# A change to a kernel

A Trainium2 kernel in raw Bass. Each change is traced through the code before it is run; then its result is given, and at the end why.

## The inputs

From the reference program:

~~~python
D_MODEL = 2048
BATCH = 1
SEQ = 256
DEPTH = 1
GRID_W = 64
CTX_LEN = 256
EPS = 1e-6
N_MOD = 6
D_MIX = D_MODEL
D_FOURIER = D_MIX // 2
N_FOURIER_GROUPS = 4
FOURIER_GROUP = D_FOURIER // N_FOURIER_GROUPS
D_SSM = D_MIX - D_FOURIER
SSM_HEAD_DIM = 64
SSM_HEADS = D_SSM // SSM_HEAD_DIM
SSM_GROUPS = 2
SSM_STATE = 128
SSM_CONV = 3
SSM_CHUNK = 128
D_BC = SSM_GROUPS * SSM_STATE
D_XBC = D_SSM + 2 * D_BC
OFF_Z = D_FOURIER
OFF_XBC = OFF_Z + D_SSM
OFF_DT = OFF_XBC + D_XBC
D_IN_PROJ = OFF_DT + 2 * SSM_HEADS
PEER_HEADS = 8
PEER_TOPK = 16
PEER_N_KEYS = 128
PEER_EXPERTS = PEER_N_KEYS * PEER_N_KEYS
PEER_KEY_DIM = 128
PEER_HALF = PEER_KEY_DIM // 2
PEER_TOKEN_BLOCK = 128
kernel_name = 'fourier_ssd_peer_hybrid_dit'
~~~

The reference program's inputs, by name, type and shape:

~~~text
x: float32 [1, 256, 2048]
c: float32 [1, 2048]
ctx: float32 [1, 256, 2048]
c_ctx: float32 [2048]
w_mod: float32 [1, 2048, 12288]
b_mod: float32 [1, 12288]
g_pre_mix: float32 [1, 2048]
g_post_mix: float32 [1, 2048]
g_pre_ffn: float32 [1, 2048]
g_post_ffn: float32 [1, 2048]
w_in: float32 [1, 2048, 3616]
w_fmix: float32 [1, 4, 256, 256]
conv_w: float32 [1, 3, 1536]
conv_b: float32 [1, 1536]
dt_bias_f: float32 [1, 16]
dt_bias_b: float32 [1, 16]
a_log_f: float32 [1, 16]
a_log_b: float32 [1, 16]
d_skip_f: float32 [1, 16]
d_skip_b: float32 [1, 16]
ssm_norm_w: float32 [1, 1024]
w_out: float32 [1, 2048, 2048]
w_query: float32 [1, 2048, 1024]
sub_keys_1: float32 [1, 8, 128, 64]
sub_keys_2: float32 [1, 8, 128, 64]
expert_u: float32 [1, 16384, 2048]
expert_v: float32 [1, 16384, 2048]
~~~

## The kernel

This version passes the check below. Parts that the changes do not touch are left out, as marked.

~~~python
from contextlib import ExitStack
import concourse.bass as bass
from concourse import mybir
F32 = mybir.dt.float32
U32 = mybir.dt.uint32
ALU = mybir.AluOpType
ACT = mybir.ActivationFunctionType
AX = mybir.AxisListType
P = 128
D = 2048
KT = D // P
NQ = 512
EPS = 1e-6
HEADS, HD = 16, 64
OFF_XBC, OFF_DT = 2048, 3584
XBLK, BBLK, NBLK = 8, 10, 12
GROUPS = 4
NF = 129
PH = 8
TOPK = 16
NKEYS = 128
UNITS = 2 * PH
GR = 4
NU = 8
EARLY = 5
# ... lines 26 to 44 stand in the diff
C_C, C_CTX, C_BMOD, C_GPM, C_GQM, C_GPF, C_GQF, C_CW, C_CB, C_NW = 0, 16, 32, 128, 144, 160, 176, 192, 228, 240
NCOL = 248
K_ID, K_ONE, K_TU, K_TL, K_MF, K_MB = range(6)
NCST = 6
KIB = 256
RING = ([("in", OFF_XBC + n * NQ) for n in range(3)]
# ... lines 51 to 59 left out
PIECES = 4
# ... lines 61 to 63 left out
LATE = 5
# ... lines 65 to 71 left out
KEYS_AFTER, PAIRS_AFTER = 1, 5
FIRST_KEYS_AFTER, FIRST_PAIRS_AFTER, FIRST_WEIGHTS_AFTER = 4, 9, 3
WEIGHTS_AFTER = 15
# ... lines 75 to 86 stand in the diff
        PS = ctx.enter_context(nc.psum_tensor("PS", [P, 8, NQ], F32))
        def sem(name):
            return ctx.enter_context(nc.semaphore(name))
        def at(kib, words):
            assert int(kib * KIB) + words <= 207 * KIB
            return arena[:, int(kib * KIB):int(kib * KIB) + words]
# ... lines 93 to 96 left out
        xrow = [at(64 + 8 * t, D) for t in range(2)]
# ... lines 98 to 117 left out
        BT = at(156, 1024).rearrange("p (g t) -> p g t", g=2)
# ... lines 119 to 124 left out
        Grow = [at(96, D), at(104, D), at(170, D), at(80, D)]
        h2T = [at(80 + 8 * t, D).rearrange("p (k t) -> p k t", k=KT) for t in range(2)]
        keys = at(152, 2048).rearrange("p (h n) -> p h n", h=PH)
        qT = at(162, 2048).rearrange("p (h t) -> p h t", h=PH)
# ... lines 129 to 143 stand in the diff
        misc = at(187.5, 896)
        temp = at(191, 16 * KIB)
        modrow = [temp[:, 512 * i:512 * i + 512] for i in range(2)]
# ... lines 147 to 154 left out
        rows_dram = nc.dram_tensor("tail_rows", (64, P), F32, kind="Internal").ap()
        cum_dram = nc.dram_tensor("cum_rows", (P, P), F32, kind="Internal").ap()
# ... lines 157 to 160 left out
        used = [0]
        def small(n, space=misc, dtype=F32):
            a = used[0]
            used[0] += n
            assert used[0] <= 896
            return space.bitcast(dtype)[:, a:a + n] if dtype != F32 else space[:, a:a + n]
        cols = small(NCOL)
# ... lines 168 to 171 left out
        ssq, rstd = small(4), small(4)
        gsq, grs = small(4), small(4)
        ysq, yss = small(8), small(2)
        xsq, fsq, fss = small(2), small(8), small(2)
        warm = small(1)
# ... lines 177 to 184 stand in the diff
        exu = exv.bitcast(U32)
# ... lines 186 to 194 stand in the diff
        def per_head(v, d, t):
            return dth(v)[:, d, t, :].unsqueeze(2).to_broadcast([P, HEADS, HD])
# ... lines 197 to 231 left out
        dram_out, grow_in = sem("dram_out"), sem("grow_in")
        x1_ready, h2_ready = [sem(n) for n in (
            "x1_ready", "h2_ready")]
# ... lines 235 to 244 stand in the diff
        nmax_ready, eexp_ready, idx_ready, gate_ready = sem("nmax_ready"), sem("eexp_ready"), sem("idx_ready"), sem("gate_ready")
        u_used, v_used, coef_ready = sem("u_used"), sem("v_used"), sem("coef_ready")
        gelu_ready, coef_done, route_step = [sem(n) for n in (
            "gelu_ready", "coef_done", "route_step")]
        tailc_ready, dtpart_ready = sem("tailc_ready"), sem("dtpart_ready")
        fsq_ready, out_ready, out_done = [sem(n) for n in (
            "fsq_ready", "out_ready", "out_done")]
        block = ctx.enter_context(nc.Block())
        def chain(eng, order):
            count = [0]
            def step(ins):
                count[0] += 1
                ins.then_inc(order, 1)
                eng.wait_ge(order, count[0])
# ... lines 259 to 261 left out
        def _(sp):
            wide = {"in": w_in, "out": w_out, "query": w_query}
            def ring_load(j):
# ... lines 265 to 275 left out
                name, c0 = RING[j]
                src = wide[name].rearrange("(k p) n -> p k n", p=P)[:, :, c0:c0 + NQ]
                for i in range(PIECES):
                    part = slice(i * KT // PIECES, (i + 1) * KT // PIECES)
                    sp.dma_start(wring[j % 2][:, part], src[:, part]).then_inc(ring_in[j % 2], 16)
            def first_piece(i):
                part = slice(i * KT // PIECES, (i + 1) * KT // PIECES)
                src = w_in.rearrange("(k p) n -> p k n", p=P)[:, part, OFF_XBC:OFF_XBC + NQ]
                sp.dma_start(wring[R_XBC][:, part], src).then_inc(piece_in[i], 16)
            def chunk_load(c):
# ... lines 286 to 290 left out
                c0 = D + c * NQ if c < 4 else (c - 4) * NQ
# ... lines 292 to 311 left out
            def decay_load(i):
                c, d = divmod(i, 2)
                r0 = 64 * d + HEADS * c
                src = cum_dram[r0:r0 + HEADS, :].rearrange("h l -> (h l)").unsqueeze(0).to_broadcast([P, HEADS * P])
# ... lines 316 to 320 left out
            def grow_load(v):
                src = rows_dram[KT * v:KT * v + KT, :].rearrange("k p -> (k p)").unsqueeze(0).to_broadcast([P, D])
# ... lines 323 to 339 left out
            sp.dma_start(dft, dft_in).then_inc(late_in, 16)
# ... lines 341 to 348 left out
            for t in range(2):
                sp.dma_start(xrow[t], x[t * P:(t + 1) * P, :]).then_inc(row_in[t], 16)
# ... lines 351 to 355 left out
            sp.wait_ge(keys_zero, 1)
            sp.dma_start(keys[0:64, :, 0:NKEYS], k1t).then_inc(keys_in, 16)
# ... lines 358 to 387 stand in the diff
            for i in range(2):
                for s in range(2):
# ... lines 390 to 392 left out
            def tail_load(s, half, k, slots=tail_slot):
                src = w_mod[k * P:(k + 1) * P, half * 1024 + 4096:half * 1024 + 5120]
                nc.gpsimd.dma_start(slots[s], src).then_inc(tail_in[s], 16)
# ... lines 396 to 447 left out
                pool.wait_ge(tail_used, 6 * KT if n < LATE else 6 * KT + n - LATE + 1)
                tail_load(n % LATE, 6 + n // KT, n % KT, tail_late)
# ... lines 450 to 458 stand in the diff
                if n < U_EARLY:
                    if n == EARLY - 1:
                        pool.wait_ge(h2_ready, 2)
                    if n >= EARLY:
                        pool.wait_ge(u_used, n - EARLY + 1)
                    gather(expert_u, early[n % EARLY], early_in[n % EARLY], n)
                    return
                if n == U_EARLY:
                    pool.wait_ge(q_ps, UNITS)
                if n >= U_EARLY + NU:
                    pool.wait_ge(u_used, n - NU + 1)
# ... lines 470 to 508 stand in the diff
            A = nc.scalar.activation
            act.wait_ge(small_in, 16 * N_SMALL)
            A(s2[:, :, 0], cols[:, C_C:C_C + KT], ACT.Silu).then_inc(s2_ready, 1)
            A(s2[:, :, 1], cols[:, C_CTX:C_CTX + KT], ACT.Silu).then_inc(s2_ready, 1)
            for t in range(4):
# ... lines 514 to 516 left out
                A(square_out, (xrow + ctxrow)[t], ACT.Square, accum_out=ssq[:, t:t + 1]).then_inc(ssq_ready, 1)
                act.wait_ge(var_ready, t + 1)
                A(rstd[:, t:t + 1], rstd[:, t:t + 1], ACT.Sqrt).then_inc(std_ready, 1)
            def hT_out(t):
                for q in range(4):
                    act.wait_ge(xt_ps, 4 * t + q + 1)
                    A(hT[:, t // 2, 4 * q:4 * q + 4, (t % 2) * P:(t % 2 + 1) * P],
                      PS[:, 4 + q, :].rearrange("p (k t) -> p k t", k=4), ACT.Copy).then_inc(ht_evac, 1)
# ... lines 525 to 690 left out
            def softmax_exp(u):
                p = u % 2
                act.wait_ge(nmax_ready, u + 1)
                A(eexp[p], tops[p], ACT.Exp, bias=nmax[:, p:p + 1], accum_out=esum[:, p:p + 1]).then_inc(eexp_ready, 1)
            h2T_out(0)
            for u in range(UNITS):
                t, h = divmod(u, PH)
                act.wait_ge(q_ps, u + 1)
                A(qT[:, h, t * P:(t + 1) * P], PS[:, 4 + u % 2, 0:P], ACT.Copy).then_inc(q_evac, 1)
# ... lines 700 to 707 left out
            scores_out(UNITS - 1)
            softmax_exp(1)
            def slots_out(blk):
# ... lines 711 to 721 stand in the diff
                    act.wait_ge(g_ps, b - 1)
                o = oh2[b % 2]
                for i in range(BATCH):
                    ins = A(o[:, i, :], iota128, ACT.Abs, bias=eT[:, 1, b * BATCH + i:b * BATCH + i + 1])
                step(ins)
# ... lines 727 to 729 left out
                ins.then_inc(oh2_ready, 1)
            def g_out(b):
                blk, t = divmod(b * BATCH, P)
                act.wait_ge(g_ps, b + 1)
                A(G[blk][:, :, t:t + BATCH], PS[:, 6 + b % 2, :].rearrange("p (t i) -> p i t", t=BATCH), ACT.Copy).then_inc(g_evac, 1)
            def diagonal(m):
                if m >= DIAGS:
                    act.wait_ge(v_used, m - DIAGS + 1)
                A(diag_slot[m % DIAGS], ident, ACT.Copy, scale=coef[:, m:m + 1]).then_inc(coef_ready, 1)
            def unit(u):
                p = u % BUF
                for g in range(TOPK // GR):
                    act.wait_ge(u_used, u * TOPK + GR * (g + 1))
                    if g == 0:
                        act.wait_ge(gate_ready, u + 1)
                    A(gelu[:, p, GR * g:GR * g + GR], dots[:, p, GR * g:GR * g + GR], ACT.Gelu).then_inc(gelu_ready, 1)
                    act.wait_ge(gelu_ready, u * (TOPK // GR) + g + 1)
                    for j in range(GR * g, GR * g + GR):
                        n = u * TOPK + j
                        A(coef[:, n:n + 1], gelu[:, p, j:j + 1], ACT.Copy, scale=gate[:, p, j:j + 1]).then_inc(coef_done, 1)
                    act.wait_ge(coef_done, u * TOPK + GR * (g + 1))
                    if g == 0 and 1 <= u < UNITS - 1:
                        softmax_exp(u + 1)
                    first = u * TOPK + GR * g
                    for n in range(first, first + GR):
                        for m in V_AT.get(n + 6, []):
                            diagonal(m)
                    for n in range(first, first + GR):
                        if n == T_AT:
                            slots_out(0)
                            coef_out(0)
                        if n == T_MORE:
                            slots_out(1)
                        if n + 4 in G_AT:
# ... lines 764 to 770 stand in the diff
                diagonal(m)
            for b in range(BATCHES):
# ... lines 773 to 794 stand in the diff
            step = chain(dve, dve_order)
            V = nc.vector
            tt, stt, ts = V.tensor_tensor, V.scalar_tensor_tensor, V.tensor_scalar
            step(V.memset(s2pad, 0.0))
            step(V.memset(tails[:, 2 * KT:4 * KT], 0.0))
            dve.wait_ge(s2_ready, 2)
            V.tensor_copy(s2pad[:, :, 0:2], s2).then_inc(s2pad_ready, 1)
            def normalise(t):
                r = rstd[:, t:t + 1]
                dve.wait_ge(ssq_ready, t + 1)
                ts(r, ssq[:, t:t + 1], 1.0 / D, EPS, ALU.mult, ALU.add).then_inc(var_ready, 1)
# ... lines 806 to 809 left out
                ts(xn[t % 2], (xrow + ctxrow)[t], r, None, ALU.mult).then_inc(xn_ready, 1)
# ... lines 811 to 843 left out
            def tail_tiles(n0, n1):
                for n in range(n0, n1):
                    half, k = divmod(n, KT)
                    slot = n % (MORE_TAILS if half < 4 else TAILS)
                    times = n // MORE_TAILS + 1 if half < 4 else 4 * KT // MORE_TAILS + (n - 4 * KT) // TAILS + 1
                    if half >= 6:
                        slot = (n - 6 * KT) % LATE
                        times = 4 * KT // MORE_TAILS + (2 * KT // TAILS if slot < TAILS else 0) + (n - 6 * KT) // LATE + 1
                    dve.wait_ge(tail_in[slot], 16 * times)
                    acc, tile = tail_acc[half], (tail_slot if half < 4 else tail_mid if half < 6 else tail_late)[slot]
# ... lines 854 to 861 left out
            def conv(b):
# ... lines 863 to 866 left out
                src, mid = convin[b % 2], convmid[b % 2][:, 0:ns, :]
# ... lines 868 to 873 left out
            for k in range(KT):
                for s in range(2):
                    ts(hT[:, s, k, :], hT[:, s, k, :], shf[:, k, s:s + 1], None, ALU.add).then_inc(ht_shift, 1)
                if k == KT // 2 - 1:
                    dve.wait_ge(beta_ps, 2)
                    V.tensor_copy(beta, PS[:, 5, 0:P].rearrange("p (b s) -> p b s", b=AHEAD)[:, :, 0:2]).then_inc(beta_ready, 1)
            for b in range(NBLK):
                conv(b)
                if b == DT_AT + 1:
# ... lines 883 to 887 left out
                    stt(dt_abs, dt_raw, -1.0, dt_raw, ALU.mult, ALU.min).then_inc(exp_in, 1)
                    dve.wait_ge(ln_ready, 1)
                    step(stt(dt, dt_raw, 0.0, dt_abs, ALU.max, ALU.add))
                    for d in range(2):
                        ea = rowv[:, 32 + 16 * d:48 + 16 * d].unsqueeze(1).to_broadcast([P, 4, HEADS])
# ... lines 893 to 898 stand in the diff
                tail_tiles(sum(TAIL_QUOTA[:b]), sum(TAIL_QUOTA[:b + 1]))
            def h3(a):
                return a.rearrange("p (h l) -> p h l", h=HEADS)
            def d_make(i):
# ... lines 903 to 907 left out
                stt(h3(E[d]), h3(E[d]), 0.0, mask, ALU.min, ALU.add).then_inc(d_ready, 1)
            def m_make(i):
# ... lines 910 to 913 left out
                for g in range(2):
                    gt = GT[:, g, c, :].unsqueeze(1).to_broadcast([P, 8, P])
                    tt(e4[:, g], e4[:, g], gt, ALU.mult).then_inc(m_ready, 1)
# ... lines 917 to 1049 left out
            go = chain(dve, route_step)
# ... lines 1051 to 1056 left out
            def pick_keys(u):
                dve.wait_ge(sc_evac, u + 1 if u <= 1 else UNITS)
                go(V.tensor_copy(s_cur, scores[u // PH][:, u % PH, :]))
                for a in range(2):
                    top16(v12[:, a, :], i12[:, a, :], s_cur[:, a * NKEYS:(a + 1) * NKEYS], s_cut)
                go(V.tensor_copy(i12f, i12))
                c3 = cand.rearrange("p (a b) -> p a b", a=TOPK)
                go(tt(c3, v12[:, 0, :].unsqueeze(2).to_broadcast([P, TOPK, TOPK]),
                      v12[:, 1, :].unsqueeze(1).to_broadcast([P, TOPK, TOPK]), ALU.add))
            def pick_pairs(u):
                p, top = u % 2, tops[u % 2]
                top16(top, pos, cand, cand_cut)
                ts(nmax[:, p:p + 1], top[:, 0:1], -1.0, None, ALU.mult).then_inc(nmax_ready, 1)
                go(ts(posh[:, 0, :], pos, 4, None, ALU.logical_shift_right))
                go(ts(posh[:, 1, :], pos, TOPK - 1, None, ALU.bitwise_and))
                for a in range(2):
                    go(tt(onehot, posh[:, a, :].unsqueeze(2).to_broadcast([P, TOPK, TOPK]),
                          iota16.unsqueeze(1).to_broadcast([P, TOPK, TOPK]), ALU.is_equal))
# ... lines 1075 to 1081 stand in the diff
                go(V.reciprocal(esum[:, p:p + 1], esum[:, p:p + 1]))
                ts(gate[:, u % BUF, :], eexp[p], esum[:, p:p + 1], None, ALU.mult).then_inc(gate_ready, 1)
                dve.wait_ge(gate_ready, u + 1)
            def dot(n):
                u, j = divmod(n, TOPK)
# ... lines 1087 to 1092 stand in the diff
                    dve.wait_ge(u_in[s], 16 * ((n - U_EARLY) // NU + 1))
                V.tensor_tensor_reduce(out=rows, in0=rows, in1=h2row[u // PH], scale=1.0,
                                       scalar=0.0, op0=ALU.mult, op1=ALU.add,
                                       accum_out=dots[:, u % BUF, j:j + 1]).then_inc(u_used, 1)
            keys_after = {FIRST_KEYS_AFTER: 1} | {TOPK * (r - 1) + KEYS_AFTER: r for r in range(2, UNITS)}
            pairs_after = {FIRST_PAIRS_AFTER: 1} | {TOPK * (r - 1) + PAIRS_AFTER: r for r in range(2, UNITS)}
# ... lines 1099 to 1144 stand in the diff
                if n in keys_after:
                    pick_keys(keys_after[n])
                if n in pairs_after:
# ... lines 1148 to 1166 stand in the diff
            M = nc.tensor.matmul
            def ring_wait(j):
# ... lines 1169 to 1274 left out
            for b in range(AHEAD, NBLK + 2):
# ... lines 1276 to 1294 left out
                if b == DT_AT + 4:
                    pe.wait_ge(cum_ready, 1)
                    nc.tensor.transpose(PS[:, 5, 0:P], cum, ident).then_inc(cum_ps, 1)
                if b == DT_AT + 2:
# ... lines 1299 to 1304 stand in the diff
            def half_chunk(j):
                c, t = divmod(j, 2)
# ... lines 1307 to 1480 left out
            def key_scores(u):
# ... lines 1482 to 1487 left out
                M(PS[:, 6 + u % 2, 0:256], qT[:, h, t * P:(t + 1) * P], keys[:, h, :], start=True, stop=True).then_inc(sc_ps, 1)
            h2_transposes(0)
            for u in range(UNITS):
# ... lines 1491 to 1494 left out
                    key_scores(max(u - 1, 0))
                if u == H2T_AT:
# ... lines 1497 to 1537 stand in the diff
                if n == T_MORE:
                    slot_transposes(1)
                for m in V_AT[n]:
# ... lines 1541 to 1543 left out
            coef_transpose(1)
            for b in range(BATCHES):
# ... lines 1546 to 1553 stand in the diff
def _layout(i):
    import numpy as np
    f = np.float32
    n = np.arange(P)
    upper = (n[:, None] <= n[None, :])
    cst = np.stack([np.eye(P), np.ones((P, P)), upper, upper.T, np.where(upper, 0, MASKED),
# ... lines 1560 to 1563 left out
    dft = waves.reshape(2, P, 3, 256).transpose(1, 0, 2, 3).astype(f)
    conv_w = np.asarray(i["conv_w"][0]).reshape(3, NBLK, P).transpose(2, 1, 0).reshape(P, 3 * NBLK)
    cols = np.concatenate([_columns(i["c"]), _columns(i["c_ctx"]), _columns(i["b_mod"]), _columns(i["g_pre_mix"]),
                           _columns(i["g_post_mix"]), _columns(i["g_pre_ffn"]), _columns(i["g_post_ffn"]),
                           conv_w, _columns(i["conv_b"]), _columns(i["ssm_norm_w"])], axis=1)
    rows = np.concatenate([np.asarray(i[k]).reshape(-1) for k in ("dt_bias_f", "dt_bias_b", "a_log_f", "a_log_b",
# ... lines 1570 to 1580 stand in the diff
    from concourse.bass_utils import run_bass_kernel_spmd
    nc = bacc.Bacc("TRN2", target_bir_lowering=False, num_devices=1)
    arrays, args = {}, []
    for name, a in zip(NAMES, _layout(inputs)):
# ... lines 1585 to 1590 left out
~~~

## The check

Each version is built for the chip and then run in the instruction-level simulator with its race detector on. The run must end, and the outputs must be finite and agree with the reference within bounds. A version can fail by a data race, a semaphore race, a deadlock, NaN or inf, wrong values, a read of memory that it has not written, or a refusal by the build. The simulator fills memory that was never written with NaN and refuses most reads of bytes that still belong to an earlier tile.

## Change 1, to the kernel above

~~~diff
--- before.py
+++ after.py
@@ -26,19 +26,27 @@
 U_EARLY = 20
 BUF = 4
 PARTS = 4
-GC, DC = 1280, 768
+HALF = D // 2
 BLK = PH * TOPK
+DENSE = UNITS - 2
+N_DENSE = DENSE * TOPK
+SLOTS = [BLK, N_DENSE - BLK]
 BATCH = 4
 BATCHES = P // BATCH
-V_SLOTS, V_MORE = 3, 5
-TILES = 5
+V_SLOTS = 4
+TILES = 4
+LAST_TILES = 3
 DIAGS = 5
-V_SPREAD, V_PE = 88, 96
-V_AT = {n: [m for m in range(V_SPREAD) if 28 + 5 * m // 2 == n] for n in range(UNITS * TOPK)}
+V_SPREAD, V_PE = 86, 96
+V_AT = {n: [m for m in range(V_SPREAD) if 28 + 9 * m // 4 == n] for n in range(N_DENSE)}
 G_AT = {146 + 2 * b: b for b in range(BATCHES)}
-T_AT, T_MORE = 140, 238
-V_LATE = {1: [88, 89, 90], 5: [91], 9: [92], 13: [93], 17: [94], 21: [95]}
-GAIN_AT, CLOSE_AT = 200, 250
+T_AT, T_MORE = 140, 214
+V_LATE = {1: [86, 87, 88, 89], 5: [90], 9: [91], 13: [92], 17: [93], 21: [94], 25: [95]}
+ITEMS = [x for i in range(2 * TOPK) for x in (("u", N_DENSE + i), ("pair", V_PE + 2 * i))]
+ITEMS += [x for i in range(2 * TOPK) for x in (("pair", V_PE + 4 * TOPK + 2 * i), ("full", N_DENSE + i))]
+N_RING = 4
+ROWS = [m for kind, i in ITEMS for m in {"u": [], "pair": [i, i + 1], "full": [i]}[kind]]
+GAIN_AT = 200
 TAILS, MORE_TAILS = 4, 8
 MASKED = -1e30
 LOWEST = -3.0e38
@@ -75,12 +83,9 @@
 STATES = [(2, 0), (3, 0), (3, 1), (2, 1), (0, 0), (1, 1)]
 def xbc_bank(b):
     return b if b < AHEAD else 6 if b == AHEAD else b % 2
-def v_place(m):
-    if m < V_PE:
-        return m % V_SLOTS, m // V_SLOTS + 1
-    s = (m - V_PE) % V_MORE
-    return s, (V_PE // V_SLOTS if s < V_SLOTS else 0) + (m - V_PE) // V_MORE + 1
-def build(nc, x, ctx_in, w_mod, w_in, w_fmix, w_out, w_query, k1t, k2t, expert_u, expert_left, expert_right,
+def ring_count(k):
+    return 16 * U_EARLY // EARLY + sum(32 if kind == "pair" else 16 for kind, _ in ITEMS[k % N_RING:k + 1:N_RING])
+def build(nc, x, ctx_in, w_mod, w_in, w_fmix, w_out, w_query, k1t, k2t, expert_u, expert_v,
           cols_in, rows_in, cst_in, dft_in, iota_in, out):
     with ExitStack() as ctx:
         arena = ctx.enter_context(nc.sbuf_tensor("arena", [P, 207 * KIB], F32))
@@ -129,15 +134,20 @@
         scores = [at(k, 2048).rearrange("p (u n) -> p u n", u=PH) for k in (96, 170)]
         uslot = [at(8 * s, D) for s in range(NU)]
         early = [at(k, D) for k in (112, 120, 128, 191, 104)]
-        vslot = [at(k, GC) for k in (152, 157, 191, 144, 162)]
-        tile = [at(k, DC) for k in (196, 175, 149, 204, 167)]
-        acc = [at(k, GC) for k in (170, 199)]
+        vslot = [at(64 + 4 * s, HALF) for s in range(V_SLOTS)]
+        bring = [at(k, D) for k in (152, 64, 72, 199)]
+        tile = [at(k, HALF) for k in (191, 195, 172, 178)]
+        acc = [at(168, HALF), at(160, D)]
         G = [at(k, P * P).rearrange("p (i t) -> p i t", i=P) for k in (80, 0)]
-        oh1, oh2 = [[at(162 + 4 * a + 2 * b, BATCH * P).rearrange("p (t i) -> p t i", t=BATCH) for b in range(2)] for a in range(2)]
+        oh1, oh2 = [[at(160 + 4 * a + 2 * b, BATCH * P).rearrange("p (t i) -> p t i", t=BATCH) for b in range(2)] for a in range(2)]
         eT, coefT = at(180.5, 2 * P).rearrange("p (a t) -> p a t", a=2), at(181.5, P)
-        e_all = [at(k, 2 * BLK) for k in (206, 183)]
+        e_all = [at(k, 2 * BLK) for k in (204.5, 205.5)]
         coef, idx = at(185, 2 * BLK), at(186, 2 * BLK).bitcast(U32)
-        squares, squares_right, grown, grown_last = [at(k, GC) for k in (88, 116)], [at(110 + 3 * b, DC) for b in range(2)], [at(96 + 3 * b, DC) for b in range(2)], at(102, GC)
+        idx_left = at(182.75, N_DENSE).bitcast(U32)
+        x1row = [at(88 + 8 * t, D) for t in range(2)]
+        squares = [at(104 + 4 * b, HALF) for b in range(4)]
+        grown = [at(120 + 8 * b, D) for b in range(2)]
+        x1_dram = nc.dram_tensor("x1_rows", (2 * P, D), F32, kind="Internal").ap()
         dft = at(178, 1536).rearrange("p (b m n) -> p b m n", b=2, m=3)
         diag_slot = [at(178 + 0.5 * s, P) for s in range(DIAGS)]
         cst = at(184, NCST * P).rearrange("p (m n) -> p m n", m=NCST)
@@ -177,8 +187,10 @@
         nmax = small(2)
         esum = small(2)
         beta = small(2 * AHEAD).rearrange("p (b s) -> p b s", s=2)
-        fixed = small(48 + P)
-        iota16, sel32, iota128 = fixed[:, 0:16], fixed[:, 16:48], fixed[:, 48:48 + P]
+        fixed = small(48)
+        iota16, sel32 = fixed[:, 0:16], fixed[:, 16:48]
+        iota128 = small(P)
+        tops, eexp = [[small(TOPK) for _ in range(2)] for _ in range(2)]
         pairs = at(182, 3 * BUF * TOPK).rearrange("p (v b k) -> p v b k", v=3, b=BUF)
         gate, dots, gelu = [pairs[:, i] for i in range(3)]
         exv = ex[:, 1152:1408]
@@ -186,9 +198,8 @@
         v12 = exv[:, 0:32].rearrange("p (a k) -> p a k", a=2)
         i12 = exu[:, 32:64].rearrange("p (a k) -> p a k", a=2)
         i12f = exv[:, 64:96].rearrange("p (a k) -> p a k", a=2)
-        tops, pos = [exv[:, 96:112], exv[:, 224:240]], exu[:, 112:128]
+        pos = exu[:, 112:128]
         posh = exu[:, 128:160].rearrange("p (a k) -> p a k", a=2)
-        eexp = [exv[:, 192:208], exv[:, 208:224]]
         ident, ones = cst[:, K_ID, :], cst[:, K_ONE, :]
         def dth(v):
             return v.rearrange("p (d t h) -> p d t h", d=2, t=4)
@@ -235,10 +246,12 @@
         h2T_ps, h2T_evac, q_ps, q_evac, keys_zero, sc_ps, sc_evac = [sem(n) for n in (
             "h2T_ps", "h2T_evac", "q_ps", "q_evac", "keys_zero", "sc_ps", "sc_evac")]
         u_in = [sem(f"u_in{s}") for s in range(NU)]
-        v_in = [sem(f"v_in{s}") for s in range(V_MORE)]
+        v_in = [sem(f"v_in{s}") for s in range(V_SLOTS)]
+        blk_done = sem("blk_done")
+        right_added = sem("right_added")
         tile_in = [sem(f"tile_in{s}") for s in range(TILES)]
-        slots_ps, slots_evac, oh1_ready, oh2_ready, oh2c_ready = [sem(n) for n in (
-            "slots_ps", "slots_evac", "oh1_ready", "oh2_ready", "oh2c_ready")]
+        slots_ps, slots_evac, oh1_ready, oh2_ready = [sem(n) for n in (
+            "slots_ps", "slots_evac", "oh1_ready", "oh2_ready")]
         g_ps, g_evac, tile_used, row_added = [sem(n) for n in (
             "g_ps", "g_evac", "tile_used", "row_added")]
         early_in = [sem(f"early_in{s}") for s in range(EARLY)]
@@ -358,30 +371,33 @@
             sp.dma_start(keys[64:P, :, NKEYS:2 * NKEYS], k2t).then_inc(keys_in, 16)
             for j in range(R_QUERY, len(RING)):
                 ring_load(j)
+            for t in range(2):
+                sp.wait_ge(x1_ready, t + 1)
+                sp.dma_start(x1_dram[t * P:(t + 1) * P, :], xrow[t]).then_inc(dram_out, 16)
             def tile_load(i):
                 if i == 0:
                     sp.wait_ge(u_used, U_EARLY)
-                elif i == 1:
+                elif i == 2:
                     sp.wait_ge(idx_ready, UNITS)
-                elif i == 2:
-                    sp.wait_ge(u_used, UNITS * TOPK)
                 elif i == 3:
-                    sp.wait_ge(slots_ps, 3)
-                elif i == 4:
                     sp.wait_ge(g_ps, 2 * BATCHES)
-                else:
+                    sp.wait_ge(v_used, V_PE)
+                elif i >= TILES:
                     sp.wait_ge(tile_used, i - TILES + 1)
-                src = expert_right.rearrange("(a b) n -> a b n", b=NKEYS)[:, i, :]
+                src = expert_v.rearrange("(a b) n -> a b n", b=NKEYS)[:, i, HALF:D]
                 sp.dma_start(tile[i % TILES], src).then_inc(tile_in[i % TILES], 16)
             for i in range(NKEYS):
                 tile_load(i)
                 if i == NKEYS // 2:
                     grow_load(3)
+                    sp.wait_ge(dram_out, 80)
+                    for t in range(2):
+                        sp.dma_start(x1row[t], x1_dram[t * P:(t + 1) * P, :]).then_inc(grow_in, 16)
             for i in range(2 * PARTS):
                 t, q = divmod(i, PARTS)
-                part = slice(*((0, NQ), (NQ, 2 * NQ), (2 * NQ, GC), (GC, D))[q])
+                part = slice(q * D // PARTS, (q + 1) * D // PARTS)
                 sp.wait_ge(out_ready, i + 1)
-                sp.dma_start(out[t * P:(t + 1) * P, part], xrow[t][:, part]).then_inc(out_done, 16)
+                sp.dma_start(out[t * P:(t + 1) * P, part], x1row[t][:, part]).then_inc(out_done, 16)
             sp.wait_ge(out_done, 2 * PARTS * 16)
         @block.gpsimd
         def _(pool):
@@ -450,9 +466,10 @@
             pool.wait_ge(tail_used, 8 * KT)
             pool.wait_ge(yt_ps, 2)
             nc.gpsimd.memset(keys, 0.0).then_inc(keys_zero, 1)
-            def gather(table, slot, arrived, n):
-                nc.gpsimd.indirect_dma_start(slot, None, table, bass.IndirectOffsetOnAxis(ap=idx[:, n:n + 1], axis=0),
+            def gather(table, slot, arrived, n, rows=idx):
+                nc.gpsimd.indirect_dma_start(slot, None, table, bass.IndirectOffsetOnAxis(ap=rows[:, n:n + 1], axis=0),
                                              ).then_inc(arrived, 16)
+            expert_half = expert_v.rearrange("e (s n) -> (e s) n", s=2)
             def gather_u(n):
                 if n % TOPK == 0:
                     pool.wait_ge(idx_ready, n // TOPK + 1)
@@ -470,39 +487,58 @@
                 s = (n - U_EARLY) % NU
                 gather(expert_u, uslot[s], u_in[s], n)
             def gather_v(m):
-                s, times = v_place(m)
                 if m == 0:
+                    pool.wait_ge(dram_out, 80)
+                if m >= V_SLOTS:
+                    pool.wait_ge(v_used, m - V_SLOTS + 1)
+                gather(expert_half, vslot[m % V_SLOTS], v_in[m % V_SLOTS], m, idx_left)
+            def item_load(k):
+                kind, i = ITEMS[k]
+                slot, arrived = bring[k % N_RING], early_in[k % N_RING]
+                if k == 0:
                     pool.wait_ge(sc_ps, UNITS)
-                if V_SLOTS <= m < V_PE + V_SLOTS:
-                    pool.wait_ge(v_used, m - V_SLOTS + 1)
-                elif m == V_PE + V_SLOTS:
-                    pool.wait_ge(u_used, UNITS * TOPK)
-                elif m == V_PE + V_SLOTS + 1:
-                    pool.wait_ge(g_ps, 2 * BATCHES)
-                elif m >= V_PE + V_MORE:
-                    pool.wait_ge(row_added, m - V_PE - V_MORE + 1)
-                gather(expert_left, vslot[s], v_in[s], m)
+                elif k in (1, 2):
+                    pool.wait_ge(v_used, V_PE)
+                elif k == 3:
+                    pool.wait_ge(idx_ready, UNITS)
+                if k >= N_RING:
+                    before, j = ITEMS[k - N_RING]
+                    if before == "u":
+                        pool.wait_ge(u_used, j + 1)
+                    else:
+                        pool.wait_ge(row_added, ROWS.index(j + 1 if before == "pair" else j) + 1)
+                if kind == "u" and i % TOPK == 0:
+                    pool.wait_ge(idx_ready, i // TOPK + 1)
+                if kind == "pair":
+                    gather(expert_half, slot[:, 0:HALF], arrived, i, idx_left)
+                    gather(expert_half, slot[:, HALF:D], arrived, i + 1, idx_left)
+                else:
+                    gather(expert_u if kind == "u" else expert_v, slot, arrived, i)
             def first_halves(b):
                 blk, t = divmod(b * BATCH, P)
                 pool.wait_ge(slots_evac, {0: 1, 1: 3}[blk])
+                if b == 0:
+                    pool.wait_ge(sc_ps, UNITS)
                 if b >= 2:
                     pool.wait_ge(g_ps, b - 1)
+                used = slice(0, SLOTS[blk])
                 for i in range(BATCH):
-                    ins = nc.gpsimd.tensor_scalar(oh1[b % 2][:, i, :], iota128, eT[:, 0, t + i:t + i + 1], None, ALU.is_equal)
+                    ins = nc.gpsimd.tensor_scalar(oh1[b % 2][used, i, :], iota128[used], eT[used, 0, t + i:t + i + 1], None, ALU.is_equal)
                 ins.then_inc(oh1_ready, 1)
             pool.wait_ge(col_ps, 8)
-            for n in range(UNITS * TOPK):
+            for n in range(N_DENSE):
                 gather_u(n)
                 for m in V_AT[n]:
                     gather_v(m)
                 if n in G_AT:
                     first_halves(G_AT[n])
+            item_load(0)
             for b in range(BATCHES):
                 first_halves(BATCHES + b)
                 for m in V_LATE.get(b, []):
                     gather_v(m)
-            for m in range(V_PE, UNITS * TOPK):
-                gather_v(m)
+            for k in range(1, len(ITEMS)):
+                item_load(k)
         @block.scalar
         def _(act):
             step = chain(act, act_order)
@@ -711,11 +747,12 @@
                 act.wait_ge(slots_ps, 2 * blk + 1)
                 if blk:
                     act.wait_ge(oh1_ready, BATCHES)
-                A(eT[:, 0, :], PS[:, 5, 0:P], ACT.Copy)
-                A(eT[:, 1, :], PS[:, 5, P:2 * P], ACT.Copy, scale=1.0 if blk else -1.0).then_inc(slots_evac, 1)
+                used = slice(0, SLOTS[blk])
+                A(eT[used, 0, :], PS[used, 2, 0:P], ACT.Copy)
+                A(eT[used, 1, :], PS[used, 2, P:2 * P], ACT.Copy, scale=1.0 if blk else -1.0).then_inc(slots_evac, 1)
             def coef_out(blk):
                 act.wait_ge(slots_ps, 2 * blk + 2)
-                A(coefT, PS[:, 4, 0:P], ACT.Copy).then_inc(slots_evac, 1)
+                A(coefT[0:SLOTS[blk], :], PS[0:SLOTS[blk], 3, 0:P], ACT.Copy).then_inc(slots_evac, 1)
             def second_halves(b):
                 act.wait_ge(slots_evac, 2)
                 if b >= 2:
@@ -764,7 +801,7 @@
                             second_halves(G_AT[n + 4])
                         if n in G_AT:
                             g_out(G_AT[n])
-            for u in range(UNITS):
+            for u in range(DENSE):
                 unit(u)
             coef_out(1)
             for m in V_LATE[1]:
@@ -773,22 +810,27 @@
                 g_out(BATCHES + b)
                 for m in V_LATE.get(b + 2, []) if b else []:
                     diagonal(m)
-            def square(dst, src, col):
-                A(dst, src, ACT.Square, accum_out=fsq[:, col:col + 1]).then_inc(fsq_ready, 1)
+            for u in range(DENSE, UNITS):
+                unit(u)
+            def square(b, src, col):
+                A(squares[b], src, ACT.Square, accum_out=fsq[:, col:col + 1]).then_inc(fsq_ready, 1)
             def last_root(blk):
                 act.wait_ge(var_ready, ROOT_F + blk + 1)
                 A(fss[:, blk:blk + 1], fss[:, blk:blk + 1], ACT.Sqrt).then_inc(std_ready, 1)
             act.wait_ge(row_added, BLK - V_PE)
             act.wait_ge(tile_used, NKEYS // 2)
-            square(squares[0], acc[0], 0)
-            A(warm, ones[:, 0:1], ACT.Sqrt)
-            act.wait_ge(tile_used, NKEYS)
-            for blk in range(2):
-                square(squares_right[blk][:, 0:NQ], PS[:, 3 + blk, :], 4 * blk + 1)
-                square(squares_right[blk][:, NQ:DC], PS[:, 5 + blk, 0:DC - NQ], 4 * blk + 2)
+            square(0, acc[0], 0)
+            A(warm, ident[:, 0:1], ACT.Sqrt)
+            act.wait_ge(row_added, len(ROWS))
+            act.wait_ge(tile_used, NKEYS - LAST_TILES)
+            square(1, acc[1][:, 0:HALF], 4)
+            act.wait_ge(blk_done, 1)
+            square(2, PS[:, 2:4, :].rearrange("p b n -> p (b n)"), 1)
             last_root(0)
-            act.wait_ge(row_added, UNITS * TOPK - V_PE)
-            square(squares[1], acc[1], 4)
+            for h in range(2):
+                act.wait_ge(right_added, h + 1)
+                part = slice(HALF + h * NQ, HALF + (h + 1) * NQ)
+                A(squares[3][:, h * NQ:(h + 1) * NQ], acc[1][:, part], ACT.Square, accum_out=fsq[:, 5 + h:6 + h]).then_inc(fsq_ready, 1)
             last_root(1)
         @block.vector
         def _(dve):
@@ -893,6 +935,7 @@
                         stt(dth(adt)[:, d], dth(dt)[:, d], -1.0, ea, ALU.mult, ALU.mult).then_inc(adt_ready, 1)
                 if b == DT_AT + 3:
                     dve.wait_ge(cum_ready, 1)
+                    ts(iota128, PS[:, 6, 256:384], -1.0, None, ALU.add)
                     tt(wst, PS[:, 6, 128:256], cum, ALU.subtract).then_inc(exp_in, 1)
                     dve.wait_ge(dec_ready, 3)
                     tt(wst, wst, dt, ALU.mult).then_inc(wst_ready, 1)
@@ -1075,7 +1118,12 @@
                     go(tt(onehot, onehot, i12f[:, a, :].unsqueeze(1).to_broadcast([P, TOPK, TOPK]), ALU.mult))
                     go(V.tensor_reduce(e_all[a][:, u * TOPK:(u + 1) * TOPK], onehot, AX.X, ALU.add))
                 e1, e2 = [e[:, u * TOPK:(u + 1) * TOPK] for e in e_all]
-                stt(idx[:, u * TOPK:(u + 1) * TOPK], e1, float(NKEYS), e2, ALU.mult, ALU.add).then_inc(idx_ready, 1)
+                at_u = slice(u * TOPK, (u + 1) * TOPK)
+                if u < DENSE:
+                    go(stt(idx[:, at_u], e1, float(NKEYS), e2, ALU.mult, ALU.add))
+                    ts(idx_left[:, at_u], idx[:, at_u], 1, None, ALU.logical_shift_left).then_inc(idx_ready, 1)
+                else:
+                    stt(idx[:, at_u], e1, float(NKEYS), e2, ALU.mult, ALU.add).then_inc(idx_ready, 1)
             def weights(u):
                 p = u % 2
                 dve.wait_ge(eexp_ready, u + 1)
@@ -1087,6 +1135,10 @@
                 if n < U_EARLY:
                     rows = early[n % EARLY]
                     dve.wait_ge(early_in[n % EARLY], 16 * (n // EARLY + 1))
+                elif n >= N_DENSE:
+                    k = ITEMS.index(("u", n))
+                    rows = bring[k % N_RING]
+                    dve.wait_ge(early_in[k % N_RING], ring_count(k))
                 else:
                     s = (n - U_EARLY) % NU
                     rows = uslot[s]
@@ -1099,46 +1151,68 @@
             weights_after = {FIRST_WEIGHTS_AFTER: 0} | {TOPK * (r - 1) + WEIGHTS_AFTER: r for r in range(1, UNITS)}
             def second_halves(b):
                 t = b * BATCH - P
+                used = slice(0, SLOTS[1])
                 if b == BATCHES:
                     dve.wait_ge(slots_evac, 4)
                 dve.wait_ge(g_ps, b - 1)
                 for i in range(BATCH):
-                    ins = ts(oh2[b % 2][:, i, :], iota128, eT[:, 1, t + i:t + i + 1], coefT[:, t + i:t + i + 1], ALU.is_equal, ALU.mult)
-                ins.then_inc(oh2c_ready, 1)
-            def add_row(m):
+                    ins = ts(oh2[b % 2][used, i, :], iota128[used], eT[used, 1, t + i:t + i + 1], coefT[used, t + i:t + i + 1],
+                             ALU.is_equal, ALU.mult)
+                ins.then_inc(oh2_ready, 1)
+            def add_row(m, row):
                 a = acc[m // BLK]
-                s, times = v_place(m)
                 c = coef[:, m:m + 1]
-                dve.wait_ge(v_in[s], 16 * times)
                 if m == V_PE:
                     dve.wait_ge(v_used, V_PE)
-                    ins = stt(a, vslot[s], c, PS.rearrange("p b n -> p (b n)")[:, 0:GC], ALU.mult, ALU.add)
+                    ins = stt(a, row, c, PS[:, 0:2, :].rearrange("p b n -> p (b n)"), ALU.mult, ALU.add)
                 elif m == BLK:
-                    ins = ts(a, vslot[s], c, None, ALU.mult)
+                    dve.wait_ge(g_ps, 2 * BATCHES)
+                    ins = ts(a[:, 0:HALF], row, c, None, ALU.mult)
+                elif m < N_DENSE:
+                    ins = stt(a[:, 0:HALF], row, c, a[:, 0:HALF], ALU.mult, ALU.add)
+                elif m == N_DENSE:
+                    ts(a[:, HALF:D], row[:, HALF:D], c, None, ALU.mult)
+                    ins = stt(a[:, 0:HALF], row[:, 0:HALF], c, a[:, 0:HALF], ALU.mult, ALU.add)
                 else:
-                    ins = stt(a, vslot[s], c, a, ALU.mult, ALU.add)
+                    ins = stt(a, row, c, a, ALU.mult, ALU.add)
                 ins.then_inc(row_added, 1)
-                dve.wait_ge(row_added, m - V_PE + 1)
-            def right_gains(blk):
-                dve.wait_ge(fsq_ready, 2 * blk + 3)
-                tt(grown[blk][:, 0:NQ], PS[:, 3 + blk, :], Grow[3][:, GC:GC + NQ], ALU.mult)
-                step(tt(grown[blk][:, NQ:DC], PS[:, 5 + blk, 0:DC - NQ], Grow[3][:, GC + NQ:D], ALU.mult))
+                dve.wait_ge(row_added, ROWS.index(m) + 1)
+            def item(k):
+                kind, i = ITEMS[k]
+                if kind == "u":
+                    dot(i)
+                    return
+                row = bring[k % N_RING]
+                dve.wait_ge(coef_done, i + 2 if kind == "pair" else i + 1)
+                dve.wait_ge(early_in[k % N_RING], ring_count(k))
+                if kind == "full":
+                    add_row(i, row)
+                else:
+                    add_row(i, row[:, 0:HALF])
+                    add_row(i + 1, row[:, HALF:D])
             def close(blk):
                 f = fss[:, blk:blk + 1]
-                left = (acc[0], grown_last)[blk]
-                dve.wait_ge(fsq_ready, {0: 3, 1: 6}[blk])
-                step(V.tensor_reduce(f, fsq[:, 4 * blk:4 * blk + 3], AX.X, ALU.add))
+                dve.wait_ge(fsq_ready, {0: 3, 1: 5}[blk])
+                n = {0: 2, 1: 3}[blk]
+                step(V.tensor_reduce(f, fsq[:, 4 * blk:4 * blk + n], AX.X, ALU.add))
                 ts(f, f, 1.0 / D, EPS, ALU.mult, ALU.add).then_inc(var_ready, 1)
+                if blk:
+                    for h in range(2):
+                        part = slice(HALF + h * NQ, HALF + (h + 1) * NQ)
+                        tt(grown[1][:, part], acc[1][:, part], Grow[3][:, part], ALU.mult)
+                else:
+                    tt(grown[0][:, HALF:D], PS[:, 2:4, :].rearrange("p b n -> p (b n)"), Grow[3][:, HALF:D], ALU.mult)
                 dve.wait_ge(std_ready, ROOT_F + blk + 1)
                 step(V.reciprocal(f, f))
-                for c0, c1 in ((0, NQ), (NQ, 2 * NQ), (2 * NQ, GC), (GC, D)):
-                    src = left[:, c0:c1] if c0 < GC else grown[blk]
-                    stt(xrow[blk][:, c0:c1], src, f, xrow[blk][:, c0:c1], ALU.mult, ALU.add).then_inc(out_ready, 1)
+                for q in range(PARTS):
+                    part = slice(q * D // PARTS, (q + 1) * D // PARTS)
+                    src = acc[0][:, part] if blk == 0 and q < PARTS // 2 else grown[blk][:, part]
+                    stt(x1row[blk][:, part], src, f, x1row[blk][:, part], ALU.mult, ALU.add).then_inc(out_ready, 1)
             pick_keys(0)
             x1_variance(1)
             pick_pairs(0)
             h2_make(1)
-            for n in range(UNITS * TOPK):
+            for n in range(N_DENSE):
                 dot(n)
                 if n in weights_after:
                     weights(weights_after[n])
@@ -1148,19 +1222,26 @@
                     pick_pairs(pairs_after[n])
             for b in range(BATCHES, 2 * BATCHES):
                 second_halves(b)
-            dve.wait_ge(coef_done, UNITS * TOPK)
-            for m in range(V_PE, UNITS * TOPK):
-                add_row(m)
-                if m == GAIN_AT:
+            pick_keys(UNITS - 1)
+            pick_pairs(UNITS - 1)
+            for k in range(len(ITEMS)):
+                item(k)
+                if ITEMS[k] == ("u", N_DENSE + TOPK - 1):
+                    weights(UNITS - 1)
+                if ITEMS[k] == ("pair", GAIN_AT):
                     dve.wait_ge(fsq_ready, 1)
                     dve.wait_ge(grow_in, 64)
-                    step(tt(acc[0], acc[0], Grow[3][:, 0:GC], ALU.mult))
-                if m == CLOSE_AT:
-                    dve.wait_ge(tile_used, NKEYS)
-                    right_gains(0)
-                    close(0)
-                    right_gains(1)
-            step(tt(grown_last, acc[1], Grow[3][:, 0:GC], ALU.mult))
+                    step(tt(acc[0], acc[0], Grow[3][:, 0:HALF], ALU.mult))
+                    dve.wait_ge(grow_in, 96)
+            dve.wait_ge(tile_used, NKEYS - LAST_TILES)
+            tt(grown[1][:, 0:HALF], acc[1][:, 0:HALF], Grow[3][:, 0:HALF], ALU.mult)
+            dve.wait_ge(blk_done, 1)
+            close(0)
+            for h in range(2):
+                part = slice(HALF + h * NQ, HALF + (h + 1) * NQ)
+                dve.wait_ge(blk_done, 2 + h)
+                tt(acc[1][:, part], acc[1][:, part], PS[:, 4 + h, :], ALU.add).then_inc(right_added, 1)
+            dve.wait_ge(right_added, 2)
             close(1)
         @block.tensor
         def _(pe):
@@ -1299,6 +1380,7 @@
                     pe.wait_ge(adt_ready, 2)
                     M(PS[:, 6, 0:64], cst[:, K_TU, :], adt[:, 0:64], start=True, stop=True)
                     M(PS[:, 6, 64:128], cst[:, K_TL, :], adt[:, 64:128], start=True, stop=True)
+                    M(PS[:, 6, 256:384], ones, cst[:, K_TU, :], start=True, stop=True)
                     M(PS[:, 6, 128:256], ones, adt, start=True, stop=True).then_inc(cum_ps, 1)
                 if b in (7, 9, 11):
                     column_sums((b - 7) // 2)
@@ -1497,41 +1579,36 @@
                     h2_transposes(1)
             key_scores(UNITS - 1)
             def expert_rows(m):
-                s, times = v_place(m)
-                pe.wait_ge(v_in[s], 16 * times)
+                pe.wait_ge(v_in[m % V_SLOTS], 16 * (m // V_SLOTS + 1))
                 pe.wait_ge(coef_ready, m + 1)
-                for c0 in range(0, GC, NQ):
-                    c1 = min(c0 + NQ, GC)
-                    ins = M(PS[:, c0 // NQ, 0:c1 - c0], diag_slot[m % DIAGS], vslot[s][:, c0:c1], start=(m == 0), stop=(m == V_PE - 1))
+                for b in range(2):
+                    ins = M(PS[:, b, :], diag_slot[m % DIAGS], vslot[m % V_SLOTS][:, b * NQ:(b + 1) * NQ], start=(m == 0), stop=(m == V_PE - 1))
                 ins.then_inc(v_used, 1)
             def slot_transposes(blk):
-                pe.wait_ge(idx_ready, PH * (blk + 1))
+                pe.wait_ge(idx_ready, (PH, DENSE)[blk])
                 if blk:
                     pe.wait_ge(slots_evac, 2)
-                part = slice(blk * BLK, (blk + 1) * BLK)
-                nc.tensor.transpose(PS[:, 5, 0:P], e_all[0][:, part], ident)
-                nc.tensor.transpose(PS[:, 5, P:2 * P], e_all[1][:, part], ident).then_inc(slots_ps, 1)
+                part = slice(blk * BLK, blk * BLK + SLOTS[blk])
+                nc.tensor.transpose(PS[0:SLOTS[blk], 2, 0:P], e_all[0][:, part], ident)
+                nc.tensor.transpose(PS[0:SLOTS[blk], 2, P:2 * P], e_all[1][:, part], ident).then_inc(slots_ps, 1)
             def coef_transpose(blk):
-                pe.wait_ge(coef_done, BLK * (blk + 1))
-                if blk:
-                    pe.wait_ge(slots_evac, 3)
-                nc.tensor.transpose(PS[:, 4, 0:P], coef[:, blk * BLK:(blk + 1) * BLK], ident).then_inc(slots_ps, 1)
+                pe.wait_ge(coef_done, blk * BLK + SLOTS[blk])
+                nc.tensor.transpose(PS[0:SLOTS[blk], 3, 0:P], coef[:, blk * BLK:blk * BLK + SLOTS[blk]], ident).then_inc(slots_ps, 1)
             def scatter(b):
                 pe.wait_ge(oh1_ready, b + 1)
-                pe.wait_ge(oh2_ready, b + 1) if b < BATCHES else pe.wait_ge(oh2c_ready, b - BATCHES + 1)
+                pe.wait_ge(oh2_ready, b + 1)
                 pe.wait_ge(g_evac, b - 1) if b >= 2 else pe.wait_ge(sc_evac, UNITS)
+                used = slice(0, SLOTS[b // BATCHES])
                 for i in range(BATCH):
-                    ins = M(PS[:, 6 + b % 2, i * P:(i + 1) * P], oh1[b % 2][:, i, :], oh2[b % 2][:, i, :], start=True, stop=True)
+                    ins = M(PS[:, 6 + b % 2, i * P:(i + 1) * P], oh1[b % 2][used, i, :], oh2[b % 2][used, i, :], start=True, stop=True)
                 ins.then_inc(g_ps, 1)
-            def all_experts(i):
-                pe.wait_ge(tile_in[i % TILES], 16 * (i // TILES + 1))
-                if i == 0:
-                    pe.wait_ge(g_evac, 2 * BATCHES)
-                for blk in range(2):
-                    for bank, c0, c1 in ((3 + blk, 0, NQ), (5 + blk, NQ, DC)):
-                        ins = M(PS[:, bank, 0:c1 - c0], G[blk][:, i, :], tile[i % TILES][:, c0:c1], start=(i == 0), stop=(i == NKEYS - 1))
-                ins.then_inc(tile_used, 1)
-            for n in range(UNITS * TOPK):
+            def all_experts(i, blk):
+                for h in range(2):
+                    ins = M(PS[:, 2 + 2 * blk + h, :], G[blk][:, i, :], tile[i % TILES][:, h * NQ:(h + 1) * NQ], start=(i == 0), stop=(i == NKEYS - 1))
+                    if i == NKEYS - 1 and blk + h:
+                        ins.then_inc(blk_done, 1)
+                return ins
+            for n in range(N_DENSE):
                 if n == T_AT:
                     slot_transposes(0)
                     coef_transpose(0)
@@ -1546,8 +1623,15 @@
                 scatter(BATCHES + b)
                 for m in V_LATE.get(b, []):
                     expert_rows(m)
-            for i in range(NKEYS):
-                all_experts(i)
+            pe.wait_ge(g_evac, 2 * BATCHES)
+            for i in range(NKEYS - LAST_TILES):
+                pe.wait_ge(tile_in[i % TILES], 16 * (i // TILES + 1))
+                all_experts(i, 0)
+                all_experts(i, 1).then_inc(tile_used, 1)
+            for blk in range(2):
+                for i in range(NKEYS - LAST_TILES, NKEYS):
+                    pe.wait_ge(tile_in[i % TILES], 16 * (i // TILES + 1))
+                    all_experts(i, blk)
 def _columns(v):
     import numpy as np
     return np.ascontiguousarray(np.asarray(v).reshape(-1, P).T)
@@ -1570,11 +1654,10 @@
                                                                   "d_skip_f", "d_skip_b")] + [np.zeros(32, f)])[None]
     keys = [np.asarray(i[k][0]).transpose(2, 0, 1) for k in ("sub_keys_1", "sub_keys_2")]
     arrays = [i["x"][0], i["ctx"][0], i["w_mod"][0], i["w_in"][0], i["w_fmix"][0], i["w_out"][0], i["w_query"][0],
-              keys[0], keys[1], i["expert_u"][0], i["expert_v"][0][:, :GC], i["expert_v"][0][:, GC:], cols, rows, cst, dft,
-              np.concatenate([np.broadcast_to(np.arange(TOPK, dtype=f), (P, TOPK)), (n[:, None] % 32 == np.arange(32)).astype(f),
-                              np.broadcast_to(n.astype(f), (P, P))], axis=1)]
+              keys[0], keys[1], i["expert_u"][0], i["expert_v"][0], cols, rows, cst, dft,
+              np.concatenate([np.broadcast_to(np.arange(TOPK, dtype=f), (P, TOPK)), (n[:, None] % 32 == np.arange(32)).astype(f)], axis=1)]
     return [np.ascontiguousarray(a) for a in arrays]
-NAMES = ["x", "ctx", "w_mod", "w_in", "w_fmix", "w_out", "w_query", "k1t", "k2t", "expert_u", "expert_left", "expert_right",
+NAMES = ["x", "ctx", "w_mod", "w_in", "w_fmix", "w_out", "w_query", "k1t", "k2t", "expert_u", "expert_v",
          "cols", "rows", "cst", "dft", "iota"]
 def kernel(**inputs):
     import concourse.bacc as bacc
~~~

### Trace

1. Inventory, in diff order.
 - Constants: `HALF`=1024, `DENSE`=14, `N_DENSE`=224, `SLOTS`=[128, 96], `V_SLOTS`=`TILES`=4, `ITEMS` of 128 entries, `ROWS`, new `V_AT` and `V_LATE`.
 - `v_place` becomes `ring_count`; one `expert_v` replaces two tables.
 - Memory: new `vslot`, `bring`, `tile`, `acc`, `oh1/oh2`, `e_all`, `idx_left`, `x1row`, `squares`, `grown`, `x1_dram`; `tops/eexp` move to `small`, and `iota128` gets a `small(P)` of its own.
 - Semaphores: `blk_done` and `right_added` added, `oh2c_ready` merged into `oh2_ready`.
 - SP: x1 stores on `dram_out`, new tile waits, x1 reloads on `grow_in`, stores from `x1row`.
 - Pool: half-row gathers, `item_load`, partition-limited one-hots.
 - ACT: transposes read from banks 2/3, reordered units, new squares.
 - DVE: iota from PSUM, `idx_left`, items, new closing.
 - PE: counting matmul, banks 0/1 for rows, 2/3 for transposes, 2 to 5 for tiles.
 - Host: array list.

2. Does `V_AT` still cover everything? m=0 is at 28; m=85 is at 28+765//4=219, below 224. `V_LATE` supplies 86 to 95. ACT looks ahead by 6 from n=22, and coef 85 exists at n=213. Closed.

3. Is `iota128` right? `ones.T @ upper` gives n+1 in column n; `ts(..., -1.0, None, ALU.add)` gives n. It fills PS[:,6,256:384], before the matmul that increments `cum_ps`; DVE reads after `cum_ready` 1, whose producer is not printed. The following `exp_in` increment and `dec_ready` wait put later uses behind it.

4. Low addresses. `vslot` is 64 to 80 KiB, over `xrow`. `gather_v(0)` waits `dram_out` 80, and `h2_ready` 2 was waited on at n=4, so both copies and the h2 reads are done. `bring[1]`, `bring[2]` reuse 64 to 80 after `v_used` 96. `bring[0]` (152) waits `sc_ps` 16, which ends the key reads.

5. `bring[3]` is 199 to 207, over `e_all` at 204.5 to 206.5. Item 3 waits `idx_ready` 16; the PE transposes of `e_all` precede `v_used` 96, waited at item 1. Closed.
 `tile[2]` at 172 overlaps `scores[1]`: `idx_ready` 16. `tile[3]` (178 to 182) overlaps diagonals, `eT`, `coefT`: `g_ps` 64 and `v_used` 96. `acc[1]` (160 to 168) overlaps one-hots: `dve.wait_ge(g_ps, 2 * BATCHES)` at m=128.
 `idx_left` ends at 182.75+0.875=183.625, below `cst` at 184. The `small` total cannot be formed, since several allocations are left out.

6. Reuse of `G[0]` at 80 to 144 KiB, 0.5 KiB per i. `grow_load(3)` and x1row (80 to 104) cover i 0 to 47; tile 64 waited `tile_used` 61. `squares[0]` (i 48 to 55) follows `tile_used` 64. The rest, up to 136 (i<112), follow `tile_used` 125.

7. Ring counts. `early_in[0]` stands at 64 after 20 early gathers over 5 slots. `ring_count(0)`=80, `ring_count(1)`=64+32=96, `ring_count(4)`=96. Each refill waits for the old use: item 5 waits `row_added` for ROWS.index(97)+1=2. All waits take the full count. Item 32 is ("u",240), with `idx_ready` 16.

8. Deadlock around units 14 and 15? `weights(14)` falls at n=223, after `softmax_exp(14)` in unit 13. `pick_pairs(15)` precedes the items; `softmax_exp(15)` runs in unit 14, `weights(15)` after u 239. Pairs need `coef_done` up to 224, reached before unit 14. `GAIN_AT` 200 needs `fsq_ready` 1, which needs unit 15 (u 255, item 62), `row_added` 32 and `tile_used` 64. Tiles need `g_ps` 64 and `g_evac` 64, both before. No cycle.

9. Merged `oh2_ready`: ACT gives 32, then DVE adds after `slots_evac` 4, which ACT issues after its own. Ordered. The removed `slots_evac` 3 wait: `coef_transpose(1)` now writes bank 3, last read by `coef_out(0)`, covered by `slots_evac` 2.

10. Block 1 transposes give 96×128 outputs, matching `used`. The one-hot matmul has K=96 from partition 0. Legal.

11. Arithmetic: left halves of m<96 in banks 0/1, then rows 96 to 127 into `acc[0]`. Block 1: left 128 to 223 in `acc[1]`; 224 starts the right half with `ts` and later ones add. Right halves of 0 to 223 come from tiles. `fsq` columns 0:2 and 4:7 match. `idx_left`=2e selects the left half of `expert_half`.

12. Closing banks: DVE reads banks 2/3 after `fsq_ready` 3, which follows ACT's `square(2,...)`. `blk_done` reaches 1, 2, 3 for banks 3, 4, 5. `right_added` orders ACT. No bank conflict.

13. `grow_in`. Four grow loads give 64, as in the earlier DVE wait of 64. SP now issues `grow_load(3)`, then `sp.wait_ge(dram_out, 80)`, then two `sp.dma_start(x1row[t], ...).then_inc(grow_in, 16)`. The `dram_out` wait concerns the stores; Pool may have passed it long before, and it says nothing of grow 3. So three DMAs can be in flight on `grow_in` between 48 and 96.

14. DVE does `dve.wait_ge(grow_in, 64)`, then `tt(acc[0], acc[0], Grow[3][:, 0:HALF], ALU.mult)`, and only afterwards `dve.wait_ge(grow_in, 96)`. Can 64 be met without grow 3? Under the Trainium skill's "DMA: Bandwidth & Descriptors", completion is not FIFO per issuing engine, and two in-flight DMAs on one semaphore can satisfy a wait meant for the first. Here 48+16 can come from an x1 reload. Does another wait close it? `fsq_ready` 1 concerns `tile_used` 64, not the grow load; `tile_in` waits cover other DMAs. No printed line does. The body of `grow_load` is left out in part, so a wait before its load may exist, but one after it is not shown.

15. Contrast `dram_out` 80 and the ring pairs: both wait for every outstanding increment. The 64 wait is the only printed intermediate one with later DMA increments unordered against it; the kernel elsewhere gives separate semaphores (`piece_in[i]`, `row_in[t]`).

16. Weighing: maps, counts, banks and order close. What remains is the wait of 64 on `grow_in`, which increments of `x1row` loads can meet. It is present on every schedule as a structure. The forecast is a semaphore race, with doubt over the hidden part of `grow_load` and over how strictly same-queue DMAs are judged.

Verdict before the run: it fails with a semaphore race (chance of passing: 40 in 100).

### Result

The version failed with a semaphore race.

~~~text
SemaphoreRace: DVE (I-7720) waits for semaphore $199 grow_in >= 64, which can be met by SP (I-332) (incremented it to 64) and also by SP (I-335) (incremented it to 96): on hardware the wait may pass after either.
~~~

## Trying a fix

Steps 13 and 14 found this fault. I-332 is likely `grow_load(3)`, and I-335, reaching 96, the second `x1row` reload; I-7720 is DVE's `dve.wait_ge(grow_in, 64)`. A repair must count all three loads before `Grow[3]` is read. DVE's wait is chosen because it leaves SP unstalled.

~~~diff
--- before.py
+++ after.py
@@ -1231,7 +1231,6 @@
                 if ITEMS[k] == ("pair", GAIN_AT):
                     dve.wait_ge(fsq_ready, 1)
-                    dve.wait_ge(grow_in, 64)
+                    dve.wait_ge(grow_in, 96)
                     step(tt(acc[0], acc[0], Grow[3][:, 0:HALF], ALU.mult))
-                    dve.wait_ge(grow_in, 96)
             dve.wait_ge(tile_used, NKEYS - LAST_TILES)
             tt(grown[1][:, 0:HALF], acc[1][:, 0:HALF], Grow[3][:, 0:HALF], ALU.mult)
~~~

The single wait takes the full 96, so no uncounted increment remains and both `Grow[3]` and `x1row` have landed. SP issues both reloads before tile 65, after `dram_out` 80, and neither depends on DVE passing item `("pair", 200)`, so no cycle appears. No memory or semaphore is added. The remaining risk is a second fault hidden by the first, such as a partial wait on `dram_out` in a left-out line. Chance of passing: 84 in 100.

The patched version passed the check.

The run confirms that the full count of 96 closes the race; the patched version was not run on a chip. The patch cures the fault. "A repair must count all three loads" is too strong: SP could wait for 64 on `grow_in` before the reloads, or these could have their own semaphore. It gives up the multiply's overlap with the two `x1row` reloads. Naming I-332 rests in part on left-out lines.

## Why change 1 failed

The deciding rule is in the Trainium skill's "DMA: Bandwidth & Descriptors": completion is not FIFO per issuing engine, and two DMAs in flight on one semaphore can satisfy a wait early. In the kernel before the change, 64 was itself the total, because no x1 reload used this semaphore.

A chip could therefore read `Grow[3]` while it still holds part of `G[0]`, giving wrong values (not run).

The trace in hindsight. The forecast was right, and by the right cause. Steps 13 and 14 decided it, and they hold. Recounted, the totals 64 and 96, the ring counts 80 and 96, item 62 and `v_used` 96 hold too.

Step 14 rested on the partly unprinted body of `grow_load`. The result settles that doubt, and also the doubt about how strictly DMAs of one queue are judged. Step 3 left the producer of `cum_ready` open and step 5 the `small` total. The patched version keeps both as they are and passes, so neither fails the check.

To carry over. When a change adds DMAs to a semaphore that already has a waiter, recompute that waiter's number: if the new DMAs can be in flight with the awaited one, then of this semaphore's counts only one that takes in all of them shows that its data has landed; a separate semaphore serves too. New DMAs that are ordered after the wait, or after the increments that it counts, leave its number as it is.
